# A change to a kernel

A Trainium2 kernel in raw Bass. Each change is traced through the code before it is run; then its result is given, and at the end why.

## The inputs

From the reference program:

~~~python
D_MODEL = 2048
BATCH = 1
SEQ = 256
DEPTH = 2
DEC_BATCH = 8
DEC_SEQ = 8
PAST_LEN = 2048
PAGE_SIZE = 128
N_MIXERS = 2
N_ATTN_LAYERS = (DEPTH + 1) // 2
N_POOL_LAYERS = DEPTH // 2
N_HEADS = 8
HEAD_DIM = D_MODEL // N_HEADS // 2
V_DIM = 2 * HEAD_DIM
N_META = 16
POOL_WINDOWS = (2, 4, 8, 16)
N_POOL_GROUPS = len(POOL_WINDOWS)
POOL_GROUP_DIM = D_MODEL // N_POOL_GROUPS
POOL_STATE = max(POOL_WINDOWS) - 1
D_FF = ((8 * D_MODEL + 3 * 256 - 1) // (3 * 256)) * 256
Q_BLOCK = 128
RMS_EPS = 1e-6
SUBLN_EPS = 1e-5
NEG_INF = -1e30
kernel_name = "hybrid_diffattn_pool_decoder_step"
_drawn_inputs = setup_inputs
def setup_inputs(seed: int = 0) -> dict:
    key = jax.random.key(seed)
    ks = jax.random.split(key, 24)
    n_pages = PAST_LEN // PAGE_SIZE
    n_pool_pages = (DEC_BATCH * n_pages * 5 + 3) // 4
    f32 = jnp.float32
    nrm = lambda k, s, sc: jax.random.normal(k, s, f32) * sc
    page_table = jax.random.permutation(ks[5], n_pool_pages)[:DEC_BATCH * n_pages]
    page_table = page_table.reshape(DEC_BATCH, n_pages).astype(jnp.int32)
    return {
        "x_prompt": nrm(ks[0], (BATCH, SEQ, D_MODEL), 1.0),
        "x_sample": nrm(ks[1], (DEC_BATCH, DEC_SEQ, D_MODEL), 1.0),
        "cache_k": nrm(ks[2], (N_ATTN_LAYERS, n_pool_pages, PAGE_SIZE, 2 * N_HEADS, HEAD_DIM), 1.0),
        "cache_v": nrm(ks[3], (N_ATTN_LAYERS, n_pool_pages, PAGE_SIZE, N_HEADS, V_DIM), 1.0),
        "state_pool": nrm(ks[4], (N_POOL_LAYERS, DEC_BATCH, POOL_STATE, D_MODEL), 1.0),
        "page_table": page_table,
        "meta_tokens": nrm(ks[6], (N_META, D_MODEL), 1.0),
        "mix_norm": 1.0 + nrm(ks[7], (DEPTH, D_MODEL), 0.1),
        "ffn_norm": 1.0 + nrm(ks[8], (DEPTH, D_MODEL), 0.1),
        "final_norm": 1.0 + nrm(ks[9], (D_MODEL,), 0.1),
        "w_qkv": nrm(ks[10], (N_ATTN_LAYERS, D_MODEL, 3 * D_MODEL), D_MODEL ** -0.5),
        "lambda_q1": nrm(ks[11], (N_ATTN_LAYERS, HEAD_DIM), 0.1),
        "lambda_k1": nrm(ks[12], (N_ATTN_LAYERS, HEAD_DIM), 0.1),
        "lambda_q2": nrm(ks[13], (N_ATTN_LAYERS, HEAD_DIM), 0.1),
        "lambda_k2": nrm(ks[14], (N_ATTN_LAYERS, HEAD_DIM), 0.1),
        "subln_gain": 1.0 + nrm(ks[15], (N_ATTN_LAYERS, V_DIM), 0.1),
        "w_o": nrm(ks[16], (N_ATTN_LAYERS, D_MODEL, D_MODEL), D_MODEL ** -0.5),
        "w_pool": nrm(ks[17], (N_POOL_LAYERS, N_POOL_GROUPS, POOL_GROUP_DIM, POOL_GROUP_DIM), POOL_GROUP_DIM ** -0.5),
        "pool_scale": 1.0 + nrm(ks[18], (N_POOL_LAYERS, D_MODEL), 0.1),
        "w_gate_up": nrm(ks[19], (DEPTH, D_MODEL, 2 * D_FF), D_MODEL ** -0.5),
        "w_down": nrm(ks[20], (DEPTH, D_FF, D_MODEL), D_FF ** -0.5),
    }
def setup_inputs(seed=0):
    import zlib
    import numpy as np
    out = dict(_drawn_inputs(seed))
    spreads = {}
    factors = {'lambda_q2': 64.0, 'lambda_k2': 27.384}
    for name, (base, spread) in spreads.items():
        noise = np.random.default_rng([zlib.crc32(name.encode()), seed]).standard_normal(out[name].shape)
        drawn = base * np.exp(spread * noise) if base else spread * noise
        out[name] = __import__('jax').numpy.asarray(drawn.astype(out[name].dtype))
    for name, factor in factors.items():
        out[name] = (out[name] * factor).astype(out[name].dtype)
    return out
~~~

## The kernel

This version passes the check below. Parts that the changes do not touch are left out, as marked.

~~~python
from contextlib import ExitStack
import numpy as np
import concourse.bass as bass
from concourse import mybir
F32 = mybir.dt.float32
F32R = mybir.dt.float32r
I32 = mybir.dt.int32
ALU = mybir.AluOpType
ACT = mybir.ActivationFunctionType
AX = mybir.AxisListType
P = 128
D = 2048
DC = D // P
SEQ, META = 256, 16
NB, NT = 8, 8
TP = META + SEQ
TS = NB * NT
T = TP + TS
ROWS = (128, 128, T - 256)
TAIL = TP - 256
H, DH, VD = 8, 128, 256
SUBS = 2 * H
F = 5632
FC = F // P
PAGE, NPAGE = 128, 16
PAST = PAGE * NPAGE
NPOOLED = 160
STATE = 15
WINDOWS = (2, 4, 8, 16)
LAM0 = 0.8 - 0.6
NEG = -1e30
ROW = 384
UNIT = 2048
RAW, SPLIT = 4, 2
BLOCKS = FC // 4
U_Q = 0
U_WO = U_Q + 16
U_F0 = U_WO + 16
U_PG = U_F0 + 12 * BLOCKS
# ... lines 40 to 46 stand in the diff
def turned_in(t):
    first = [v for v in (t - TURN_LAG,) if 0 <= v < PAGES - GROUP]
    return first + (list(range(PAGES - GROUP, PAGES)) if t == STEPS - 1 else [])
def valued_in(t):
    if t < PAGES:
        return [v for v in (t - VALUE_LAG,) if v >= 0]
    return [PAGES - VALUE_LAG, PAGES - VALUE_LAG + 1] if t == PAGES else list(range(PAGES - GROUP, PAGES))
TILES = 3 * H
PHASES = 4
PA0 = 1
KV_BLOCKS = 2 * H
KV_RAW, KV_HI = 3, 2
KV_STEPS = 14
KV_QUOTA = (2, 2, 3, 2, 2, 3, 2)
def projections():
    chunks, ends = {}, {}
    for block in range(KV_BLOCKS):
        t, c = len(KV_QUOTA) * block, 0
        for n, count in enumerate(KV_QUOTA):
            chunks[t + n] = [(block, c + i) for i in range(count)]
            c += count
        ends[t + len(KV_QUOTA)] = block
    return chunks, ends
KV_AT, KV_END = projections()
KV_FIRST = {4 * block + c // 4: t for t, work in reversed(KV_AT.items()) for block, c in reversed(work)}
KV_LAST = {4 * block + c // 4: t for t, work in KV_AT.items() for block, c in work}
# ... lines 73 to 75 left out
HX_AT = {124 + c: c for c in range(4)}
HX_BANKS = (4, 4, 4, 4) + 4 * (6, 7, 4)
BACK_AT = (113, 115, 117, 119, 121)
def state_ahead(g):
    if g < 4 * NB:
        i, first = g // 4, g % 4 == 0
        if first:
            return 4 * NB if i == NEW_SEQ[0] else 5 * NB
        return g - 1
    i = NEW_SEQ[g - 4 * NB]
    return 5 * NB if i == NEW_SEQ[0] else 4 * i + 3
def page_order():
    order = [("k", n) for n in range(5)]
    for t in range(STEPS):
        if 5 <= t < PAGES:
            order.append(("k", t))
        order.extend(("v", v) for v in valued_in(t))
        for n in range(KV_RAW, 4 * KV_BLOCKS):
            if KV_LAST[n - 3] + 2 == t:
                order.append(("w", n))
        if t == PAGES - 2:
            order.append(("o", 0))
    return order
PAGE_ORDER = page_order()
IN_STEPS = [x + (half,) for x in PAGE_ORDER if x[0] in "kv" for half in range(2)]
PAGE_LOAD = {what: n for n, what in enumerate(IN_STEPS)}
# ... lines 102 to 111 stand in the diff
        out.append((slot, turns[slot], last[slot]))
        last[slot], turns[slot] = n, turns[slot] + 1
    return out
PAGE_SLOT = page_slots()
FREE_USES = [
    ("in", {3: 2, 4: 5, 5: 5, 6: 4, 7: 4}),
    ("n0", {7: 1}),
    ("qg", {b: 4 for b in range(4)}),
    ("hx", {4: 8, 6: 4, 7: 4}),
    ("wo", {b: 4 for b in range(4)}),
    ("n1", {7: 1}),
    ("f0", {**{b: 2 * BLOCKS for b in range(4)}, **{b: 4 * BLOCKS for b in range(4, 8)}}),
    ("n2", {7: 1}),
    ("ut", {b: 3 for b in range(4)}),
    ("pb", {b: 4 for b in range(4, 8)}),
    ("pg", {b: 2 for b in range(8)}),
    ("n3", {7: 1}),
    ("f1", {**{b: 2 * BLOCKS for b in range(4)}, **{b: 4 * BLOCKS for b in range(4, 8)}}),
    ("n4", {7: 1}),
    ("out", {0: 2, 1: 2, 2: 2, 3: 2, 4: 2, 5: 1, 6: 1}),
]
OUT_BANKS = (0, 1, 2, 3, 4, 5, 6, 0, 1, 2, 3, 4)
BY_UNIT = {"qg", "wo", "f0", "f1", "pg"}
def before(phase, bank, full):
    n = 0
    for name, uses in FREE_USES:
# ... lines 138 to 199 left out
def trunk(nc, x_prompt, x_sample, cache_k, cache_v, state_pool, page_table, meta_tokens, mix_norm, ffn_norm,
# ... lines 201 to 205 left out
    with ctx:
        arena = {"at": nc.sbuf_base}
        def place(name, shape, dt=F32, at=None):
            size = 4
            for n in shape[1:]:
                size *= n
            if at is None:
                at = (arena["at"] + 63) // 64 * 64
                arena["at"] = at + size
            return nc.alloc_sbuf_tensor_at(name, shape, dt, offset=at)
# ... lines 216 to 221 left out
        halves_at = region(SPLIT * 2 * UNIT * 4)
        halves = [place(f"halves{i}", [P, 2, UNIT], F32R, halves_at + i * 2 * UNIT * 4) for i in range(SPLIT)]
        whi = [w[:, 0, :] for w in halves]
        wlo = [w[:, 1, :] for w in halves]
        raw = [place(f"raw{i}", [P, UNIT]) for i in range(RAW)]
# ... lines 227 to 259 left out
        z = hid_at + 6 * HB
        gate = place("gate", [P, 2, T], F32, z); z += 2 * T * 4
        hid = place("hid", [P, 2, T], F32, z); z += 2 * T * 4
        r_ffn = place("r_ffn", [P, T], F32, z); z += T * 4
        hid_end = z
        mean_sq = hid[:, 1, :]
        sq = [gate[:, i, :] for i in range(2)]
        acc = hid[:, 0, :]
        band_at = x_at + 3 * D * 4
        band = place("band", [P, 4, BAND_W], F32, band_at)
        state_tm = place("state_tm", [P, D], F32, band_at + 4 * BAND_W * 4)
        assert 3 * D * 4 + 4 * BAND_W * 4 + D * 4 <= 2 * FULL
        z = hT_at
        kv_raw = [place(f"kv_raw{i}", [P, 1024], F32, z + i * 4096) for i in range(KV_RAW)]
        kv_lo = [place(f"kv_lo{i}", [P, 1024], F32R, z + i * 4096) for i in range(KV_RAW)]; z += KV_RAW * 4096
        kv_hi = [place(f"kv_hi{i}", [P, 1024], F32R, z + i * 4096) for i in range(KV_HI)]; z += KV_HI * 4096
        assert z <= hT_at + DC * T * 4
        aT_new = place("aT_new", [P, 2, 144], F32, hT_at)
        qp_new = place("qp_new", [P, SUBS * (32 + 2)], F32, hT_at + 14 * T * 4)
        late = [place(f"page{5 + i}", [P, UNIT], F32, x_at + 3 * D * 4 + i * UNIT * 4) for i in range(2)]
        assert 3 * D * 4 + 2 * UNIT * 4 <= 2 * FULL
        z = halves_at
        kTh = [place(f"kTh{i}", [P, 2, T], F32, z + i * 2 * T * 4) for i in range(2)]; z += 2 * 2 * T * 4
        k_tm = place("k_tm", [P, 3, VD], F32, z); z += 3 * VD * 4
        v_tm = [place(f"v_tm{i}", [P, 2, VD], F32, z + i * 2 * VD * 4) for i in range(2)]; z += 2 * 2 * VD * 4
        vTh = place("vTh", [P, 2, T], F32, z); z += 2 * T * 4
# ... lines 286 to 296 stand in the diff
        sc_new = [place(f"sc_new{i}", [P, ROWS[2]], F32, z + i * ROWS[2] * 4) for i in range(2)]
        z += 2 * ROWS[2] * 4
        assert z <= c_at
        z = c_at
        v_new = place("v_new", [P, D], F32, z); z += D * 4
        k_new = place("k_new", [P, SUBS, ROWS[2]], F32, z); z += SUBS * ROWS[2] * 4
        o_all = place("o_all", [P, NB, VD], F32, z); z += NB * VD * 4
        assert z <= c_at + 5376 * 4
        z = c_at + 5376 * 4 + T * 4
        o_n = place("o_n", [P, VD], F32, z); z += VD * 4
        run = place("run", [P, 144], F32, z); z += 144 * 4
        assert z <= c_at + 3 * D * 4
        def in_gaps(i):
            return i < NB - 1
        def qp_of(buf, odd):
            return buf[:, :].rearrange("p (a b) -> p a b", a=4)[:, odd::2, 0:P]\
                .rearrange("p a (m x) -> p a m x", x=32)[:, :, :, 0:NT]
        def q_strip(i, a, b):
            if in_gaps(i):
                return gaps[i % 2][:, 4 * a + b, :]
            return qp_last[:, 128 * a + 32 * b:128 * a + 32 * b + 32]
        def aT_strip(t, h):
            return t[:, :, :].rearrange("p a x -> p (a x)")[:, 32 * h:32 * h + 32]
        def aT_of(t):
            return t[:, :, 0:P].rearrange("p a (m x) -> p a m x", x=32)[:, :, :, 0:2 * NT]
        neg_max = lambda g: run[:, g:g + 1]
# ... lines 323 to 361 left out
        half = small[:, 56:64]
# ... lines 363 to 367 left out
        ps = [ctx.enter_context(nc.psum_tensor(f"ps{b}", [P, 512], F32)) for b in range(8)]
        def sem(name):
            return ctx.enter_context(nc.semaphore(name))
        raw_full = [sem(f"raw_full{i}") for i in range(RAW)]
        hi_ready = [sem(f"hi_ready{i}") for i in range(SPLIT)]
        split_ready = [sem(f"split_ready{i}") for i in range(SPLIT)]
        unit_used = [sem(f"unit_used{i}") for i in range(SPLIT)]
# ... lines 375 to 386 left out
        page_full = [sem(f"page_full{i}") for i in range(SLOTS)]
# ... lines 388 to 392 left out
        s_full, s_out, smax_step, smax, sexp, sums_run, pt_full, pt_out, v_half, v_done, o_upd = map(
            sem, ("s_full", "s_out", "smax_step", "smax", "sexp", "sums_run", "pt_full", "pt_out", "v_half", "v_done",
# ... lines 395 to 468 left out
        def probs_at(v):
            return 2 * P if v < PAGES - GROUP else P * (v % GROUP)
# ... lines 471 to 475 left out
        def _(sp):
            def load(src, n, i=0, step=0, dst=None):
                slot, turn = nth(n, RAW, i, step)
                if n >= RAW:
                    half_slot, half_turn = nth(n - RAW, SPLIT, i, step)
                    sp.wait_ge(split_ready[half_slot], half_turn + 1)
                out = raw[slot][:, :] if dst is None else dst(raw[slot])
                sp.dma_start(out, src).then_inc(raw_full[slot], 16)
# ... lines 484 to 491 left out
            def rows(dst, at, done):
                sp.dma_start(dst[0:META, 0, at], meta_tokens[:, at]).then_inc(done, 16)
                sp.dma_start(dst[META:P, 0, at], xp[0:P - META, at]).then_inc(done, 16)
                sp.dma_start(dst[:, 1, at], xp[P - META:2 * P - META, at]).then_inc(done, 16)
                sp.dma_start(dst[0:TAIL, 2, at], xp[2 * P - META:SEQ, at]).then_inc(done, 16)
                sp.dma_start(dst[TAIL:ROWS[2], 2, at], xs[:, at]).then_inc(done, 16)
# ... lines 498 to 502 left out
            def kv_load(n):
                block, part = divmod(n, 4)
                col = (1 + block % 2) * D + VD * (block // 2)
                if n >= KV_RAW:
                    sp.wait_ge(kv_used, n - KV_RAW + 1)
                sp.dma_start(kv_raw[n % KV_RAW][:, :].rearrange("p (c n) -> p c n", c=4),
# ... lines 509 to 511 left out
                kv_load(n)
            sp.wait_ge(ids_in, 16)
            def page(flat, at):
                n = sp.value_load(page_ids[0:1, at:at + 1], min_val=0, max_val=NPOOLED - 1)
                return flat[bass.ds(n * PAGE, PAGE), :]
            def page_used(n):
                kind, at, half = IN_STEPS[n]
                if kind == "k":
                    sp.wait_ge(kt_full, 4 * at + 2 * half + 2)
                else:
                    sp.wait_ge(v_done if half else v_half, at + 1)
            n = 0
            for kind, at in PAGE_ORDER:
                if kind == "w":
                    kv_load(at)
                    continue
                if kind == "o":
                    for slot in range(2):
                        page_used(max(n for n in range(len(IN_STEPS)) if PAGE_SLOT[n][0] == slot))
                    load(cols256(wo, 0, 0), U_WO, dst=as8)
                    continue
                src = page(kflat, at) if kind == "k" else page(vflat, at)
                for half in range(2):
                    slot, _, had = PAGE_SLOT[n]
                    if had is not None:
                        page_used(had)
# ... lines 538 to 545 stand in the diff
                    n += 1
            for j in range(1, RAW):
                for half in range(2):
                    page_used(max(n for n in range(len(IN_STEPS)) if PAGE_SLOT[n][0] == 2 * j + half))
                load(cols256(wo, 1024 * (j % 2), 256 * (j // 2)), U_WO + j, dst=as8)
            for i in range(0, 3):
                for j in range(4):
                    load(cols256(wo, 1024 * (j % 2), 512 + 512 * i + 256 * (j // 2)), U_WO + 4 + j, i, 4, dst=as8)
            def ffn(layer, base):
                gu = w_gate_up.rearrange("a k n -> (a k) n")
                dn = w_down.rearrange("a k n -> (a k) n")
                def pair(n, f0, i, step):
                    for j in range(4):
                        col = f0 + (F if j >= 2 else 0)
                        load(cols256(gu, layer * D + 1024 * (j % 2), col), n + j, i, step, dst=as8)
                def down(n, row, i, step):
                    for d in range(4):
                        src = dn[bass.ds(layer * F + row, 512), 512 * d:512 * d + 512]
                        load(src.rearrange("(c p) n -> p c n", p=P), n + d, i, step, dst=as4)
                pair(base, 0, 0, 0)
                pair(base + 4, 256, 0, 0)
                for i in range((BLOCKS - 1) // 2):
                    for b in range(2):
                        n = base + 8 + 12 * b
                        f0 = 1024 * i + 512 * (b + 1)
                        pair(n, f0, i, 24)
# ... lines 572 to 579 left out
            for n in range(1, 12, 2):
                b = OUT_BANKS[n]
                sp.wait_ge(bank_free[b], bank_n("out", b, OUT_BANKS[:n].count(b)) + 1)
                sp.dma_start(y_rows(n), y_set(n)).then_inc(y_stored, 16)
            sp.wait_ge(y_stored, 16 * 12)
        @block.gpsimd
        def _(pool):
# ... lines 587 to 590 left out
            pow_half(rt0[:, :], ms0[:, :], half[:, 0:3]).then_inc(rt0_set, 1)
            def block_rows(block):
# ... lines 593 to 606 left out
                two, last = kv_out(block)
                pool.dma_start(prompt[0:256, col].rearrange("(t p) n -> p t n", p=P), two).then_inc(done, 16)
                pool.dma_start(prompt[256:TP, col], last[0:TAIL, :]).then_inc(done, 16)
                pool.dma_start(sample[:, col], last[TAIL:ROWS[2], :]).then_inc(done, 16)
# ... lines 611 to 615 left out
            def row_back(n):
# ... lines 617 to 621 left out
                if n == 0:
                    pool.wait_ge(kv_used, 4 * KV_BLOCKS)
                    pool.wait_ge(s_full, NPAGE * (NB - 1))
                pool.dma_start(dst, src).then_inc(back_in, 16)
            for t in range(STEPS + 2):
# ... lines 627 to 630 left out
                if n is not None:
                    pool.wait_ge(pa_ms, n + 1)
                    pow_half(prs, pms, half[:, 0:1]).then_inc(pa_rs, 1)
# ... lines 634 to 637 left out
                if t in PAIR_AT:
                    pool.wait_ge(o_ms, PAIR_AT[t] + 1)
                    pow_half(o_rs_of, o_ms_of, half[:, 0:1]).then_inc(o_rs, 1)
            pool.wait_ge(o_ms, 4)
            pow_half(o_rs_of, o_ms_of, half[:, 0:1]).then_inc(o_rs, 1)
# ... lines 643 to 650 left out
            def row_rates(k):
                pool.wait_ge(bank_free[7], bank_n(f"n{k}", 7, 0) + 1)
                pow_half(row_r, row_ms, half[:, 0:3]).then_inc(row_r_set, 1)
# ... lines 654 to 686 left out
        def _(act):
# ... lines 688 to 698 left out
            def split_hi(n, i=0, step=0):
                r, kr = nth(n, RAW, i, step)
                t, kt = nth(n, SPLIT, i, step)
                act.wait_ge(raw_full[r], 16 * (kr + 1))
                act.wait_ge(unit_used[t], kt + 1)
                act.activation(whi[t][:, :], raw[r][:, :], ACT.Copy).then_inc(hi_ready[t], 1)
            act.wait_ge(bank_free[3], 2)
            for c in range(DC):
                b = 4 + c % 4
                act.wait_ge(bank_full[b], bank_n("in", b, c // 4, True))
                act.activation(xhi[:, c, :], ps[b][:, 0:T], ACT.Copy, scale=gain_of(0, c)).then_inc(norm_hi, 1)
# ... lines 710 to 728 left out
            def chunk(k, c, c0):
                act.wait_ge(*chunk_done(k, c))
                if k % 2:
                    act.activation((yhi if k == 1 else x1hi)[:, c, c0:T], hT[:, c, c0:T], ACT.Copy,
# ... lines 733 to 735 left out
                act.activation((sq[c % 2] if c else acc)[:, c0:T], hT[:, c, c0:T], ACT.Square).then_inc(squares, 1)
            def turned_rows(n):
                quad, tile = n // 3, n % 3
                b, r = n % 4, ROWS[tile]
                act.wait_ge(bank_full[b], bank_n("ut", b, n // 4, True))
                act.activation(y_tm[0:r, tile, 512 * quad:512 * quad + 512], ps[b][0:r, :], ACT.Copy)\
                    .then_inc(bank_free[b], 1)
            for n in range(4, 16):
                split_hi(U_Q + n)
            def kv_split_hi(n):
                act.wait_ge(kv_full[n % KV_RAW], 16 * (n // KV_RAW + 1))
                if n >= KV_HI:
                    act.wait_ge(kv_used, n - KV_HI + 1)
                act.activation(kv_hi[n % KV_HI][:, :], kv_raw[n % KV_RAW][:, :], ACT.Copy).then_inc(kv_hi_set, 1)
            def kv_rows(block):
                h, b = block // 2, 4
                act.wait_ge(kv_turned, block + 1)
                if block % 2 == 0:
                    act.wait_ge(k_stored, 48 * h)
                elif h >= 2:
                    act.wait_ge(v_stored, 48 * (h - 1))
                    act.wait_ge(pa_out, 3 * (h - 1))
                two, last = kv_out(block)
                act.activation(two[:, :, 0:P], ps[b][:, 0:2 * P].rearrange("p (t x) -> p t x", t=2), ACT.Copy)\
                    .then_inc(kv_act, 1)
# ... lines 761 to 769 stand in the diff
                if v >= 4:
                    act.wait_ge(v_done, v - 3)
                at = probs_at(v)
                src = ps[2][:, at:at + P].rearrange("p (m a x) -> p a m x", a=2, x=2 * NT)
                act.activation(aT_of(aT[v % 4]), src, ACT.Copy).then_inc(pt_out, 1)
            def exps(g):
                act.wait_ge(smax, g + 1)
                act.activation(sc[g % 3][:, :], sc[g % 3][:, :], ACT.Exp, bias=neg_max(g), accum_out=part_sum(g))\
                    .then_inc(sexp, 1)
                act.activation(shrink(g), neg_max(state_ahead(g)), ACT.Exp, bias=neg_max(g), scale=-1.0)\
                    .then_inc(sexp, 1)
            def new_exps(n):
                g = 4 * NB + n
                act.wait_ge(nmax, n + 1)
                act.activation(sc_new[n % 2][:, :], sc_new[n % 2][:, :], ACT.Exp, bias=neg_max(g),
                               accum_out=part_sum(g)).then_inc(nexp, 1)
                act.activation(shrink(g), neg_max(state_ahead(g)), ACT.Exp, bias=neg_max(g), scale=-1.0)\
                    .then_inc(nexp, 1)
            def new_probs_out(n):
                act.wait_ge(nt_full, n + 1)
                act.wait_ge(n_clear, 1)
                if n:
                    act.wait_ge(nv_done, n)
                src = ps[4][0:ROWS[2], P:2 * P].rearrange("p (m a x) -> p a m x", a=2, x=2 * NT)
                act.activation(aT_of(aT_new)[0:ROWS[2]], src, ACT.Copy).then_inc(nt_out, 1)
            def out_squares(p):
# ... lines 796 to 799 left out
            def out_features(p):
                act.wait_ge(o_turned, p + 1)
                for f in range(2):
                    dst = qT[:, f::2, TP + 2 * NT * p:TP + 2 * NT * p + 2 * NT].rearrange("p h (i q) -> p i h q", i=2)
                    act.activation(dst, ps[5][:, 2 * P + P * f:3 * P + P * f].rearrange("p (i h q) -> p i h q", i=2, q=NT),
                                   ACT.Copy).then_inc(o_out, 1)
            def back_features(c):
                b, k = hx_bank(c)
                act.wait_ge(bank_full[b], bank_n("hx", b, k, True))
                act.activation(hT[:, c, :], ps[b][:, 0:T], ACT.Copy).then_inc(bank_free[b], 1)
# ... lines 810 to 815 left out
            def tile_turned(n):
                _, _, r, _, nk = tile_of(n)
                act.wait_ge(pa_turned, n + 1)
                for k in range(nk):
                    kk = (P, P, TAIL)[k]
                    act.activation(pa_t[0:kk, k, 0:r], ps[6][0:kk, P * k:P * k + r], ACT.Copy).then_inc(pa_taken, 1)
# ... lines 822 to 826 left out
            def tile_features(n):
                h, qt, r, _, _ = tile_of(n)
                act.wait_ge(pa_back, n + 1)
                act.activation(qT[:, 2 * h:2 * h + 2, P * qt:P * qt + r],
                               ps[6][:, 0:2 * P].rearrange("p (f x) -> p f x", f=2)[:, :, 0:r], ACT.Copy)\
# ... lines 832 to 835 left out
            for t in range(PAGES):
# ... lines 837 to 857 left out
                if t % GROUP == 0 and t > 0:
                    exps(t // GROUP - 1)
# ... lines 860 to 869 left out
            probs_out(PAGES - GROUP - 1)
            exps(PAGES // GROUP - 1)
            for c in (4, 6):
                back_features(c)
            for v in range(PAGES - GROUP, PAGES):
# ... lines 875 to 884 left out
            for c in range(DC):
                act.activation(xhi[:, c, :], qT[:, c, :], ACT.Copy).then_inc(x_hi, 1)
# ... lines 887 to 894 left out
            def ffn(k, phase, base, c0):
                def pair(n, i, step, order, buf, first=False):
# ... lines 897 to 907 left out
                    for e in range(2):
                        act.activation(buf[:, e, c0:T], hid[:, e, c0:T], ACT.Copy).then_inc(hid_hi, 1)
# ... lines 910 to 936 left out
            act.activation(band[:, :, at:at + hi - lo], band[:, :, at:at + hi - lo], ACT.Copy, scale=row_r[:, 1:2])\
                .then_inc(band_scaled, 1)
            turned_rows(10)
            for c in range(DC):
                b = 4 + c % 4
                act.wait_ge(bank_full[b], bank_n("pb", b, c // 4, True))
                act.activation(pool_hi_t[:, c, :], ps[b][:, 0:T], ACT.Copy).then_inc(pool_hi, 1)
# ... lines 944 to 946 left out
            act.activation(u_out[0:ROWS[2], :], y_tm[0:ROWS[2], 2, :], ACT.Copy, scale=row_r[0:ROWS[2], 2:3])\
# ... lines 948 to 957 left out
            for n in range(0, 12, 2):
# ... lines 959 to 961 left out
                act.activation(y_tm[0:r, tile, 512 * quad:512 * quad + 512], ps[b][0:r, :], ACT.Copy,
# ... lines 963 to 966 left out
        def _(dve):
            dve.memset(ones[:, :], 1.0).then_inc(ones_set, 1)
            dve.memset(half, -0.5).then_inc(ones_set, 1)
            dve.memset(zero, 0.0).then_inc(ones_set, 1)
            dve.wait_ge(ones_set, 3)
            def split_lo(n, i=0, step=0):
                r, _ = nth(n, RAW, i, step)
                t, kt = nth(n, SPLIT, i, step)
                dve.wait_ge(hi_ready[t], hi_turn(n, i, step))
                dve.tensor_tensor(wlo[t][:, :], raw[r][:, :], whi[t][:, :].bitcast(F32), ALU.subtract)\
# ... lines 977 to 1040 left out
            def chunk(k, c, c0):
# ... lines 1042 to 1047 left out
                elif c:
# ... lines 1049 to 1065 left out
            def q_evac(n):
                t, kt = nth(U_Q + n, SPLIT)
                for e in range(2):
                    b = 2 * (n // 2 % 2) + e
                    dve.wait_ge(unit_used[t], kt + 2)
# ... lines 1071 to 1085 left out
            def kv_rows(block):
# ... lines 1087 to 1090 left out
                elif h >= 2:
                    dve.wait_ge(v_stored, 48 * (h - 1))
                    dve.wait_ge(pa_out, 3 * (h - 1))
                two, last = kv_out(block)
                dve.tensor_scalar(two[:, :, P:2 * P], ps[b + 1][:, 0:2 * P].rearrange("p (t x) -> p t x", t=2), 1.0, None,
                                  ALU.mult).then_inc(kv_dve, 1)
                dve.tensor_scalar(last[0:ROWS[2], P:2 * P], ps[b + 1][0:ROWS[2], 2 * P:3 * P], 1.0, None, ALU.mult)\
                    .then_inc(kv_dve, 1)
            for n in range(1, 16):
                if 3 <= n < 15:
                    split_lo(U_Q + n + 1)
                elif n == 15:
# ... lines 1103 to 1108 left out
                if n == 7:
                    for a in gaps:
                        dve.memset(a[:, :, :], 0.0).then_inc(padded, 1)
                    dve.memset(qp_last[:, :], 0.0).then_inc(padded, 1)
                    dve.memset(run[:, :], 0.0).then_inc(padded, 1)
                    dve.memset(o_all[:, :, :], 0.0).then_inc(padded, 1)
                if n == 9:
                    dve.wait_ge(padded, 4)
                    dve.memset(neg_max(5 * NB), 1e30).then_inc(padded, 1)
            def query_rows(i, odd):
                return qT[:, odd::2, TP + NT * i:TP + NT * i + NT].rearrange("p (a m) x -> p a m x", m=4)
            def queries(i):
                for odd in range(2):
                    src = query_rows(i, odd)
                    if not in_gaps(i):
                        dve.tensor_scalar(qp_of(qp_last, odd), src, 1.0, None, ALU.mult).then_inc(qp_set, 1)
                        continue
                    for n in range(2):
                        a = odd + 2 * n
                        dst = gaps[i % 2][:, 4 * a:4 * a + 4, NT * a:NT * a + NT]
                        dve.tensor_scalar(dst, src[:, n, :, :], 1.0, None, ALU.mult).then_inc(qp_set, 1)
            def new_queries(n):
                if n > 1:
                    dve.wait_ge(n_full, n)
                for odd in range(2):
                    dve.tensor_scalar(qp_of(qp_new, odd), query_rows(NEW_SEQ[n], odd), 1.0, None, ALU.mult)\
# ... lines 1135 to 1143 stand in the diff
                dve.wait_ge(s_full, t + 1)
                if g >= 3:
                    dve.wait_ge(pt_full, GROUP * (g - 2))
                at = PAGE * (t % GROUP)
                dve.scalar_tensor_tensor(out=sc[g % 3][:, at:at + PAGE], in0=alibi, scalar=pagestep[:, m:m + 1],
                                         in1=ps[2][:, 0:PAGE], op0=ALU.add, op1=ALU.add).then_inc(s_out, 1)
            def maxima(g):
                dve.wait_ge(s_out, GROUP * (g + 1))
                dve.tensor_reduce(group_max[0], sc[g % 3][:, :], AX.X, ALU.max).then_inc(smax_step, 1)
                dve.wait_ge(smax_step, g + 1)
                dve.scalar_tensor_tensor(out=neg_max(g), in0=group_max[0], scalar=-1.0, in1=neg_max(state_ahead(g)),
                                         op0=ALU.mult, op1=ALU.min).then_inc(smax, 1)
            def add_sums(g):
                i = g // GROUP
                dve.wait_ge(sexp, 2 * g + 2)
                dve.scalar_tensor_tensor(out=run_sum(i), in0=run_sum(i), scalar=shrink(g), in1=part_sum(g),
                                         op0=ALU.mult, op1=ALU.add).then_inc(sums_run, 1)
            def add_values(g):
                i = g // GROUP
                dve.wait_ge(v_done, GROUP * (g + 1))
                dve.scalar_tensor_tensor(out=o_all[:, i, :], in0=o_all[:, i, :], scalar=shrink(g), in1=ps[3][:, 0:VD],
                                         op0=ALU.mult, op1=ALU.add).then_inc(o_upd, 1)
            def new_scores_out(n):
                dve.wait_ge(n_full, n + 1)
                if n >= 2:
                    dve.wait_ge(nt_full, n - 1)
# ... lines 1170 to 1252 left out
            for t in range(PAGES):
# ... lines 1254 to 1262 left out
                for v in valued_in(t - 1):
                    if v % GROUP == GROUP - 1:
                        add_values(v // GROUP)
                if t - 2 in NEW_AT:
                    new_values(NEW_AT[t - 2])
                if tile_at(t, 1) is not None:
                    tile_bias(tile_at(t, 1))
                if tile_at(t, 2) is not None:
                    tile_join(tile_at(t, 2))
                if tile_at(t, 4) is not None:
                    tile_normed(tile_at(t, 4))
                if t - 1 in PAIR_AT:
                    out_normed(PAIR_AT[t - 1])
                keys_out(t, 3)
                if tile_at(t, 1) is not None:
                    tile_max(tile_at(t, 1))
                if t - 1 in NEW_AT:
                    new_sums(NEW_AT[t - 1])
                if tile_at(t, 3) is not None:
                    tile_means(tile_at(t, 3))
                if t % GROUP == 1 and 0 <= t // GROUP - 1 < PAGES // GROUP:
                    add_sums(t // GROUP - 1)
                if t % NPAGE == 2 and t // NPAGE + 1 in range(2, NB):
                    dve.wait_ge(s_full, NPAGE * (t // NPAGE))
                    queries(t // NPAGE + 1)
                if t in HX_AT and HX_AT[t] % 2:
                    back_features(HX_AT[t])
                if t == min(NEW_AT) - 1:
                    dve.wait_ge(kv_used, 4 * KV_BLOCKS)
                    dve.memset(aT_new[:, :, :], 0.0).then_inc(n_clear, 1)
                    for e in range(2):
# ... lines 1294 to 1300 stand in the diff
                    new_scores_out(NEW_AT[t])
                if t in PAIR_AT:
                    out_means(PAIR_AT[t])
            split_lo(U_WO)
            add_values(PAGES // GROUP - 2)
            for c in (5, 7):
                back_features(c)
            add_sums(PAGES // GROUP - 1)
            factors(3)
            back_features(9)
            add_values(PAGES // GROUP - 1)
            out_means(3)
            back_features(11)
            out_normed(3)
            for c in (13, 15):
                back_features(c)
            dve.wait_ge(pa_done, TILES)
            dve.wait_ge(o_out, 8)
            for c in range(DC):
                dve.wait_ge(x_hi, c + 1)
                dve.tensor_tensor(xlo[:, c, :], qT[:, c, :], xhi[:, c, :].bitcast(F32), ALU.subtract)\
                    .then_inc(x_ready, 1)
            dve.wait_ge(v_stored, 48 * H)
            for c in range(DC - 3, DC):
                dve.wait_ge(*back_done(c))
            def o_evac(i, j):
# ... lines 1327 to 1329 left out
                for e in range(2):
                    b = 2 * (j // 2) + e
                    h = hT[:, 4 * i + 2 * (j // 2) + e, :]
                    dve.wait_ge(unit_used[t], kt + 2)
# ... lines 1334 to 1341 left out
            def ffn(k, phase, base, c0):
                w = T - c0
                r = r_ffn
                def pair(n, i, step, order, hi, lo, first=False):
# ... lines 1346 to 1351 left out
                    dve.wait_ge(unit_used[t], kt + 2)
# ... lines 1353 to 1358 left out
                    dve.wait_ge(unit_used[t], kt + 2)
# ... lines 1360 to 1371 left out
                def down(n, i, step, order):
                    for d in range(4):
                        last = order == BLOCKS - 1
                        if last and k == 0 and d > 1:
# ... lines 1376 to 1381 left out
                        for e in range(4):
                            if e < 3:
                                dve.wait_ge(down_part, 12 * (k * BLOCKS + order) + 3 * d + e + 1)
                            else:
                                dve.wait_ge(unit_used[t], kt + 2)
                            h = hT[:, 4 * d + e, c0:T]
                            dve.tensor_tensor(h, h, ps[4 + e][:, 0:w], ALU.add).then_inc(bank_free[4 + e], 1)
                            if last and 4 * d + e > 0:
# ... lines 1390 to 1418 left out
            for c in range(DC):
# ... lines 1420 to 1422 left out
                else:
                    t, kt = nth(U_PG + g, SPLIT)
                    dve.wait_ge(unit_used[t], kt + 2)
# ... lines 1426 to 1445 left out
        def _(pe):
            for s in unit_used:
# ... lines 1448 to 1475 left out
            def three(out, w_hi, w_lo, a_hi, a_lo, first, last, swap=False):
# ... lines 1477 to 1480 left out
                for n, (l, r) in enumerate(ops):
                    mm = pe.matmul(out, l, r, start=first and n == 0, stop=last and n == 2)
# ... lines 1483 to 1489 left out
            def fm_block(n, i, step, banks, ready, c0, x=(xhi, xlo), between=None):
                for half_ in range(2):
# ... lines 1492 to 1499 left out
                    mm.then_inc(unit_used[t], 1)
# ... lines 1501 to 1565 left out
            for b in range(2):
                pe.wait_ge(bank_free[b], bank_n("qg", b, 3) + 1)
            def page_in(kind, at, half):
                slot, turn, _ = PAGE_SLOT[PAGE_LOAD[kind, at, half]]
                pe.wait_ge(page_full[slot], 16 * (turn + 1))
                return pages[slot]
            def turn_keys(t, half_):
                src = page_in("k", t, half_)
                for g in (2 * half_, 2 * half_ + 1):
                    pe.wait_ge(kt_dve if g % 2 else kt_act, 2 * t + half_)
                    for e in range(4):
                        c = 4 * (g % 2) + e
                        mm = pe.transpose(ps[g % 2][:, P * e:P * e + P], src[:, P * c:P * c + P], ident)
                    mm.then_inc(kt_full, 1)
            def score_strips():
                for a in range(4):
                    for b in range(4):
                        yield b, a, 2 * (b + 4 * (a // 2)) + a % 2
            def scores(t):
                i, m = divmod(t, NPAGE)
                pe.wait_ge(kt_act, 2 * t + 2)
                pe.wait_ge(kt_dve, 2 * t + 2)
                if m == 0:
                    pe.wait_ge(qp_set, 4 * i + (4 if in_gaps(i) else 2))
                if t == 0:
                    for b in range(2, 4):
                        pe.wait_ge(bank_free[b], bank_n("qg", b, 3) + 1)
                if t:
                    pe.wait_ge(s_out, t)
                if 0 <= t - TURN_LAG < PAGES - GROUP:
# ... lines 1596 to 1602 stand in the diff
                g = v // GROUP
                pe.wait_ge(sexp, 2 * g + 2)
                pe.wait_ge(s_out, min(v + TURN_LAG, PAGES))
                if v:
                    pe.wait_ge(pt_out, min(v, PAGES - GROUP))
                at = PAGE * (v % GROUP)
                to = probs_at(v)
                pe.transpose(ps[2][:, to:to + P], sc[g % 3][:, at:at + PAGE], ident).then_inc(pt_full, 1)
            def values(v):
                pe.wait_ge(pt_out, v + 1)
                if v % GROUP == 0 and v:
                    pe.wait_ge(o_upd, v // GROUP)
                for h in range(H):
                    a, b = divmod(h, 4)
                    if b == 0:
                        src = page_in("v", v, a)
                    mm = pe.matmul(ps[3][32 * b:32 * b + 32, 0:VD], aT_strip(aT[v % 4], h), src[:, VD * b:VD * b + VD],
                                   start=(v % GROUP == 0 and a == 0), stop=(v % GROUP == GROUP - 1 and a == 1),
                                   skip_group_check=True)
                    if h == 3:
                        mm.then_inc(v_half, 1)
                mm.then_inc(v_done, 1)
            def new_scores(n):
                if n:
                    pe.wait_ge(qn_set, 2 * n)
                if n == 0:
                    pe.wait_ge(kn_set, H)
                    pe.wait_ge(kv_act, 2 * KV_BLOCKS)
                    pe.wait_ge(kv_dve, 2 * KV_BLOCKS)
                else:
                    pe.wait_ge(nt_out, n)
                for b, a, j in score_strips():
# ... lines 1635 to 1652 left out
            def join_halves(p):
                pe.wait_ge(comb_set, 2 * p + 2)
                pe.wait_ge(n_upd, NB)
                for e in range(2):
                    i = 2 * p + e
                    pe.wait_ge(o_upd, GROUP * (i + 1))
# ... lines 1659 to 1709 left out
                    mm = pe.transpose(ps[6][:, P * e:P * e + r], pa_o[0:r, P * e:P * e + P], ident[0:r, 0:r])
                mm.then_inc(pa_back, 1)
            for t in range(PAGES):
                work = list(KV_AT.get(t, ()))
                turn_keys(t, 0)
                if t in KV_END:
                    turn_block(KV_END[t])
                elif work:
                    project(*work.pop(0))
                turn_keys(t, 1)
                for v in turned_in(t):
                    turn_probs(v)
                if t - 1 in NEW_AT:
                    turn_new_probs(NEW_AT[t - 1])
                if t - 1 in PAIR_AT:
                    turn_out(PAIR_AT[t - 1])
                if t in PAIR_AT:
                    join_halves(PAIR_AT[t])
                if tile_at(t, 4) is not None:
                    tile_back(tile_at(t, 4))
                if t in HX_AT:
                    turn_back(HX_AT[t])
                for block, cc in work:
                    project(block, cc)
                if tile_at(t, 2) is not None:
# ... lines 1735 to 1743 stand in the diff
                    new_scores(NEW_AT[t])
                if tile_at(t, 2) is not None:
                    tile_values(tile_at(t, 2))
            turn_probs(PAGES - GROUP - 1)
            for v in valued_in(PAGES):
                values(v)
            for c in range(4, 8):
                turn_back(c)
            for v in turned_in(STEPS - 1):
                turn_probs(v)
            for c in range(8, 10):
                turn_back(c)
            for v in valued_in(STEPS - 1):
                values(v)
            turn_back(10)
            join_halves(3)
            for c in range(11, 15):
                turn_back(c)
            turn_out(3)
            turn_back(15)
            fm_phase(U_WO, "wo", lambda cc: pe.wait_ge(x_ready, cc + 1))
            def ffn(k, phase, base, c0, after):
                w = T - c0
                x = (yhi, ylo) if k == 0 else (x1hi, x1lo)
                def ready(cc):
# ... lines 1769 to 1780 left out
                def down(n, i, step, order, a, after=None):
# ... lines 1782 to 1785 left out
                    for d in range(4):
                        t = unit_ready(n + d, i, step)
                        if after is not None and d == 0:
# ... lines 1789 to 1793 left out
                            for e in range(4):
                                for c in range(2, 4):
                                    mm = down_part_of(t, e, c, a)
                                mm.then_inc(down_part if e < 3 else unit_used[t], 1)
                        else:
                            for e in range(4):
# ... lines 1800 to 1802 left out
                                mm.then_inc(down_part if e < 3 else unit_used[t], 1)
# ... lines 1804 to 1847 left out
            for g in range(4):
# ... lines 1849 to 1852 left out
                for e in range(4):
# ... lines 1854 to 1859 left out
                    mm.then_inc(pg_part if e < 3 else unit_used[t], 1)
# ... lines 1861 to 1869 left out
def kernel(**inputs):
# ... lines 1871 to 1877 left out
    data["consts"] = _np.concatenate(list(constants().values()), axis=1).astype(_np.float32)
# ... lines 1879 to 1888 left out
~~~

## The check

Each version is built for the chip and then run in the instruction-level simulator with its race detector on. The run must end, and the outputs must be finite and agree with the reference within bounds. A version can fail by a data race, a semaphore race, a deadlock, NaN or inf, wrong values, a read of memory that it has not written, or a refusal by the build. The simulator fills memory that was never written with NaN and refuses most reads of bytes that still belong to an earlier tile. The race detector takes semaphore waits and drains, with what follows from them, as order. Queue order serves between TensorE's matmuls and transposes, except in the row-tile case below; on another engine it does not order a compute instruction's write after an earlier compute instruction's read, whatever the distance. It also counts as data races, when nothing orders them, two engines on one PSUM bank and 32-partition quadrant, reads included; two matmuls from different row tiles of one tiling mode into one bank and quadrant; and two Pool instructions in which different Q7 cores both read or both write the same 16 partitions, the cores being counted from each operand's start partition. A wait on an engine's compute instruction covers its earlier compute instructions. Most reads of SBUF or PSUM bytes last written under another tensor's name are refused, padding included.

## Change 1, to the kernel above

~~~diff
--- before.py
+++ after.py
@@ -40,7 +40,7 @@
 U_F1 = U_PG + 4
 U_END = U_F1 + 12 * BLOCKS
 PAGES = NB * NPAGE
-SLOTS = 14
+SLOTS = 12
 GROUP = 4
 TURN_LAG, VALUE_LAG = 5, 6
 STEPS = PAGES + 2
@@ -102,10 +102,10 @@
 MORE_FROM = PAGE_LOAD["k", KV_STEPS * H + 3, 0]
 LESS_FROM = PAGE_LOAD["k", PAGES - 3, 0]
 def page_slots():
-    last, turns, out = {i: None for i in range(10)}, {i: 0 for i in range(SLOTS)}, []
+    last, turns, out = {i: None for i in range(2 * RAW)}, {i: 0 for i in range(SLOTS)}, []
     for n in range(len(IN_STEPS)):
         if n == MORE_FROM:
-            last.update({i: None for i in range(10, SLOTS)})
+            last.update({i: None for i in range(2 * RAW, SLOTS)})
         if n == LESS_FROM:
             del last[0], last[1]
         slot = min(last, key=lambda i: -1 if last[i] is None else last[i])
@@ -286,11 +286,11 @@
         pa_s = place("pa_s", [P, 2, TP], F32, z); z += 2 * TP * 4
         pa_t = place("pa_t", [P, 3, P], F32, z); z += 3 * P * 4
         aT = [place(f"aT{i}", [P, 2, 144], F32, z + i * 288 * 4) for i in range(4)]; z += 4 * 288 * 4
-        page4 = place("page4", [P, UNIT], F32, z); z += UNIT * 4
+        keyT = [place("keyT1", [P, UNIT], F32, z)]; z += UNIT * 4
         assert z <= halves_at + SPLIT * 2 * UNIT * 4
-        pages = [w[:, 1024 * half:1024 * half + 1024] for w in raw + [page4] + late for half in range(2)]
+        pages = [w[:, 1024 * half:1024 * half + 1024] for w in raw + late for half in range(2)]
         z = b_at
-        keyT = place("keyT", [P, UNIT], F32, z); z += UNIT * 4
+        keyT = [place("keyT0", [P, UNIT], F32, z)] + keyT; z += UNIT * 4
         sc = [place(f"sc{i}", [P, GROUP * PAGE], F32, z + i * GROUP * PAGE * 4) for i in range(3)]
         z += 3 * GROUP * PAGE * 4
         qp_last = place("qp_last", [P, SUBS * (32 + 2)], F32, z); z += SUBS * (32 + 2) * 4
@@ -538,8 +538,6 @@
                     elif slot < 2 * RAW:
                         half_slot, half_turn = nth(U_Q + 12 + slot // 2, SPLIT)
                         sp.wait_ge(split_ready[half_slot], half_turn + 1)
-                    elif slot < 2 * RAW + 2:
-                        sp.wait_ge(unit_used[1], 9)
                     else:
                         sp.wait_ge(kv_used, 4 * KV_BLOCKS)
                     sp.dma_start(pages[slot], src[:, 1024 * half:1024 * half + 1024]).then_inc(page_full[slot], 16)
@@ -761,9 +759,9 @@
                 act.activation(last[0:ROWS[2], 0:P], ps[b][0:ROWS[2], 2 * P:3 * P], ACT.Copy).then_inc(kv_act, 1)
             def keys_out(t, g):
                 act.wait_ge(kt_full, 4 * t + g + 1)
-                if t:
-                    act.wait_ge(s_full, t)
-                act.activation(keyT[:, 512 * g:512 * g + 512], ps[g % 2][:, :], ACT.Copy)\
+                if t > 1:
+                    act.wait_ge(s_full, t - 1)
+                act.activation(keyT[t % 2][:, 512 * g:512 * g + 512], ps[g % 2][:, :], ACT.Copy)\
                     .then_inc(kt_act, 1)
             def probs_out(v):
                 act.wait_ge(pt_full, v + 1 if v < PAGES - GROUP else PAGES)
@@ -1135,9 +1133,9 @@
                         .then_inc(qn_set, 1)
             def keys_out(t, g):
                 dve.wait_ge(kt_full, 4 * t + g + 1)
-                if t:
-                    dve.wait_ge(s_full, t)
-                dve.tensor_scalar(keyT[:, 512 * g:512 * g + 512], ps[g % 2][:, :], 1.0, None, ALU.mult)\
+                if t > 1:
+                    dve.wait_ge(s_full, t - 1)
+                dve.tensor_scalar(keyT[t % 2][:, 512 * g:512 * g + 512], ps[g % 2][:, :], 1.0, None, ALU.mult)\
                     .then_inc(kt_dve, 1)
             def scores_out(t):
                 g, m = t // GROUP, t % NPAGE
@@ -1294,7 +1292,9 @@
                         dve.memset(combs[e][:, :], 0.0).then_inc(padded, 1)
                     dve.memset(qp_new[:, :], 0.0).then_inc(padded, 1)
                     dve.wait_ge(padded, 9)
-                scores_out(t)
+                if t % 2:
+                    scores_out(t - 1)
+                    scores_out(t)
                 if t % GROUP == GROUP - 1:
                     maxima(t // GROUP)
                 if t in NEW_AT:
@@ -1596,7 +1596,7 @@
                     pe.wait_ge(pt_out, t - TURN_LAG + 1)
                 for b, a, j in score_strips():
                     mm = pe.matmul(ps[2][32 * b:32 * b + 32, 0:PAGE], q_strip(i, a, b),
-                                   keyT[:, P * j:P * j + P], start=(a == 0), stop=(a == 3),
+                                   keyT[t % 2][:, P * j:P * j + P], start=(a == 0), stop=(a == 3),
                                    skip_group_check=True)
                 mm.then_inc(s_full, 1)
             def turn_probs(v):
@@ -1735,9 +1735,13 @@
                     tile_turn(tile_at(t, 2))
                 if tile_at(t, 0) is not None:
                     tile_scores(tile_at(t, 0))
-                scores(t)
-                for v in valued_in(t):
-                    values(v)
+                if t % 2:
+                    scores(t - 1)
+                    for v in valued_in(t - 1):
+                        values(v)
+                    scores(t)
+                    for v in valued_in(t):
+                        values(v)
                 if t - 1 in NEW_AT:
                     new_values(NEW_AT[t - 1])
                 if t in NEW_AT:
~~~

### Trace

1. Hunks in order.
 - `SLOTS` goes from 14 to 12, which changes the `page_full` semaphore count.
 - `page_slots` opens with slots 0..7 and adds 8..11 at `MORE_FROM`.
 - `page4` becomes `keyT1` at the same SBUF offset, `pages` drops `page4`, and `keyT` is now a list of two.
 - SP loses the branch that waited on `unit_used[1]` for slots 8 and 9.
 - ACT and DVE `keys_out` write `keyT[t % 2]` and wait `s_full >= t - 1` when t > 1.
 - DVE runs `scores_out(t - 1)` and `scores_out(t)` on odd t only.
 - PE `scores` reads `keyT[t % 2]`.
 - PE issues scores and values for two steps, on odd t only.

2. Space and slot count. `keyT1` has shape [P, UNIT], as `page4` had, so `assert z <= halves_at + ...` sees the same sum. `pages` has 4 raw + 2 late = 6 tensors, or 12 halves, matching `SLOTS = 12`. The late tensors move from slots 10..13 to 8..11. They still reach the `else` branch with `sp.wait_ge(kv_used, 4 * KV_BLOCKS)`, because 8 is not below `2 * RAW` = 8. This closes.

3. Can SP block with only eight early slots? The order begins k0 k1 k2 k3 k4 k5 k6 v0 k7 v1 k8 v2 k9 v3, two halves each. Four pages fit, so k4 reuses k0's slots and waits `kt_full >= 2` and then 4, which PE gives at step 0. Then k5 follows k1, k6 follows k2, v0 follows k3, k7 follows k4, v1 follows k5, k8 follows k6, and v2 follows v0. At PE step 7 the pages needed are k7, v0 and v1, whose predecessors k4, k3 and k5 are turned by step 5. At step 9, v2 and v3 need v0 and v1 consumed, which step 7 does. The ring itself forms no cycle.

4. First write of `keyT1`: who ordered it after the old `halves` users? `keys_out(1, g)` waits `kt_full >= 4 * 1 + g + 1`, so at least 5. That is signalled by PE transposes of page 1, which follow the Q matmuls on the PE queue. A wait on an engine's compute instruction covers its earlier compute instructions, so those reads are done. The splitting writes of ACT and DVE preceded the matmuls through `split_ready` and `hi_ready`. The removed `unit_used[1]` wait guarded a DMA that no longer exists. The four writes of 512 columns fill all 2048 before `scores(1)`, which waits `kt_act >= 4` and `kt_dve >= 4`. This closes.

5. Reuse of `keyT`. `keys_out(2, 0)` overwrites buffer 0, last read by `scores(0)`. It waits `s_full >= 1`, the increment of `scores(0)`. `keys_out(3)` waits 2, which covers `scores(1)`. In general `s_full >= t - 1` covers `scores(t - 2)`. For even t that was issued at step t - 1, and for odd t at step t - 2, so PE has it ahead of `turn_keys(t)` in both cases. There is no race and no block here.

6. PSUM bank 2 within a pair. At step 1 PE issues `scores(0)`, then `scores(1)`, which waits `s_out >= 1`. DVE at step 1 has done `keys_out(1, 3)` and then runs `scores_out(0)` on `s_full >= 1`, raising `s_out` to 1. PE then writes, and `scores_out(1)` follows on `s_full >= 2`. The values between the two scores use bank 3. The alternation closes.

7. Step 3 and the softmax. `scores(2)` and `scores(3)` bring `s_full` to 4, and DVE brings `s_out` to 4. Since 3 % 4 == 3, `maxima(0)` runs with `s_out >= 4` met. ACT at step 4 runs `exps(0)` on `smax >= 1`, so `sexp` becomes 2. Odd steps end each group, so this part closes.

8. Step 4 on PE: `turn_keys(4, 0)` and `turn_keys(4, 1)` run. `keys_out(4)` needs `s_full >= 3`, which is present. The parity test skips the scores, so `s_full` stays 4 and `s_out` stays 4. DVE also skips `scores_out` at step 4.

9. Step 5 on PE, in queue order: `turn_keys(5, 0)`, projection, `turn_keys(5, 1)`, then `for v in turned_in(t): turn_probs(v)`. With `TURN_LAG` = 5, `turned_in(5)` is [0]. Can `turn_probs(0)` pass?
 - Its first wait is `sexp >= 2`, which step 7 supplies.
 - Its second is `pe.wait_ge(s_out, min(v + TURN_LAG, PAGES))`, that is `s_out >= 5`.
 - The fifth increment comes from `scores_out(4)`, which waits `dve.wait_ge(s_full, t + 1)` = 5.
 - The fifth `s_full` comes from `scores(4)`. PE now issues it under `if t % 2: scores(t - 1)` in the same step 5, after `turn_probs(0)`.

 Before the change, `scores(4)` was issued at the end of step 4, ahead of this wait. Now PE waits for work that lies behind the wait in its own program order.

10. Is there another source for `s_out` or a way around? `scores_out` is the printed incrementer, once per page, and `maxima(g)` with `GROUP * (g + 1)` and `scores` with `s_out >= t` both rest on that count. The Trainium skill's TensorE page lets only LDWEIGHTS be pulled ahead, while matmuls stay in program order. `scores(4)` therefore cannot overtake, and its own wait `s_out >= 4` is irrelevant because it is never reached. The other engines follow PE into the stall: DVE sits at `scores_out(4)`, and ACT stops at the first later `keys_out` or `probs_out(0)`, which needs `pt_full >= 1`.

11. Remaining places. At an even t, `turn_probs` waits `s_out >= t`, with `scores_out(t - 1)` run at odd step t - 1, so only odd steps are bad. `values(v)` at odd t needs `pt_out >= v + 1` with v at most t - 6, whose turn was issued at step t - 1 or earlier, so that shift alone is sound. `add_values` at t = 10 finds v = 3 issued at step 9. The last loop step is 127, which is odd, so no pair is left over.

12. Weighing: the slots, buffer placement, first write and double buffering all hold on the printed lines. The one fault is certain on every schedule. At step 5 the wait `s_out >= 5` in `turn_probs(0)` precedes `scores(4)` on PE, and `scores_out(4)` depends on `scores(4)`. No race or unwritten read was found before it. The forecast is a deadlock.

Verdict before the run: it deadlocks (chance of passing: 2 in 100).

### Result

The version deadlocked.

~~~text
DeadlockException: Deadlock detected!
simulate(): machine quiescent with 35 timeline(s) still parked — deadlock:
  core 0 I-10916: parked on SemWait { wait: SyncWait { sync_type: semaphore, id: 189, ant_name: Some("s_full"), wait_mode: sem_ge_imm, wait_value: Some(5), wait_reg: None }, receive_overhead_ns: 7 }
  core 0 I-16593: parked on SemWait { wait: SyncWait { sync_type: semaphore, id: 190, ant_name: Some("s_out"), wait_mode: sem_ge_imm, wait_value: Some(5), wait_reg: None }, receive_overhead_ns: 29 }
~~~

## Trying a fix

Step 9 of the trace found this fault. The parked wait for `s_out` 5 is the one in `turn_probs(0)`, and the parked wait for `s_full` 5 is the one in `scores_out(4)`. The waits around bank 2 must follow the paired order.

~~~diff
--- before.py
+++ after.py
@@ -1593,6 +1593,6 @@
                 if t:
                     pe.wait_ge(s_out, t)
-                if 0 <= t - TURN_LAG < PAGES - GROUP:
-                    pe.wait_ge(pt_out, t - TURN_LAG + 1)
+                if 0 <= (t | 1) - TURN_LAG < PAGES - GROUP:
+                    pe.wait_ge(pt_out, (t | 1) - TURN_LAG + 1)
                 for b, a, j in score_strips():
                     mm = pe.matmul(ps[2][32 * b:32 * b + 32, 0:PAGE], q_strip(i, a, b),
@@ -1603,5 +1603,5 @@
                 g = v // GROUP
                 pe.wait_ge(sexp, 2 * g + 2)
-                pe.wait_ge(s_out, min(v + TURN_LAG, PAGES))
+                pe.wait_ge(s_out, min(v + TURN_LAG - 1 + v % 2, PAGES))
                 if v:
                     pe.wait_ge(pt_out, min(v, PAGES - GROUP))
~~~

An even `v` is turned with scores up to `v + 3` issued, so `s_out >= v + 4` protects bank 2 and can be met. `scores(4)` now follows `turn_probs(0)`, so it needs `pt_out >= 1`, lest it collide with `probs_out(0)`; `t | 1` gives that for every pair. ACT reaches that copy without needing the new scores. The main risk is a left-out line that relied on the old even-step scores or values. Chance of passing: 80 in 100.

The patched version passed the check.

The run confirms that both edits together remove the deadlock and pass; neither was tested alone, and the patched version was not run on a chip. The patch cures the fault and keeps `SLOTS = 12`, both `keyT` buffers and the pairing; the added wait for `pt_out` forbids only what the bank rule forbids: PE writing an even page's scores to bank 2 before `probs_out` has copied.

"An even `v` is turned with scores up to `v + 3` issued" fails at `v` = 126, where `PAGES` caps the wait at 128. That ACT reaches the copy without the new scores was a guess, since the call of `probs_out` in its loop is left out; the run ended, so ACT did reach it.

## Why change 1 failed

The deciding rule is the TensorE page's statement in the Trainium skill that matmuls stay in program order, so a wait on PE cannot be met by work queued behind it on PE. Before the change `scores(t)` ran in every step and preceded the next step's `turn_probs`.

The second rule concerns PSUM: two engines may not touch one bank and 32-partition quadrant together, at disjoint columns either. Before the change each step's `scores(t)` waited for the copy of the probabilities turned in that same step. With pairing, the even page's scores come one step later, behind one more `turn_probs`, so the old count misses a read by ACT of `ps[2]`. The deadlock hid this, and no run showed it alone.

A chip would hang too (not run); the hangs page lists unsatisfiable waits.

The trace in hindsight. The forecast of a deadlock was right, and step 9 decided it. Step 12 is false in "The one fault": there are two. The change also leaves `scores(4)` without a `pt_out` wait and `scores(6)` waiting only for 2 where `turn_probs(2)` needs 3, so PE may write bank 2 while ACT reads it. Step 6 followed bank 2 only between PE and DVE and never tested ACT's `probs_out`. The patched version closes this through `(t | 1) - TURN_LAG + 1`. The result bears out step 10's reading that no other source raises `s_out`; step 4 partly rested on left-out Q matmul lines.

To carry over. When work is moved to another loop step, recompute on every queue each wait whose count was tied to the old step: first whether its producer, or work that the producer itself waits for, now lies behind the wait, then whether the waits on the shared PSUM bank still cover every reader.
